# A change to a kernel

A Trainium2 kernel in raw Bass. Each change is traced through the code before it is run; then its result is given, and at the end why.

## The inputs

From the reference program:

~~~python
D_MODEL = 1024
BATCH = 1
SEQ = 512
DEPTH = 1
DEC_BATCH = 1
DEC_SEQ = 32
PAST_LEN = 128
CHUNK = 64
Q_BLOCK = 128
H_A = 8
DH_A = 64
WA = H_A * DH_A
H_B = 8
DK_B = 64
DV_B = 128
QK_B = H_B * DK_B
V_B = H_B * DV_B
CONV_W = 4
CONV_DIM = 2 * QK_B + V_B
N_GROUPS = 4
EXPERTS_PER_GROUP = 8
N_EXPERTS = N_GROUPS * EXPERTS_PER_GROUP
TOP_K = 2
D_EXPERT = 512
MOE_BLOCK = 128
EPS = 1e-6
IN_SPLITS = (WA, WA, WA, H_A, QK_B, QK_B, V_B, H_B, H_B, V_B, D_MODEL, D_MODEL)
D_IN = 3 * WA + H_A + 2 * QK_B + V_B + 2 * H_B + V_B + 2 * D_MODEL
kernel_name = "fox_gdn_hier_moe_streaming_step"
_drawn_inputs = setup_inputs
def setup_inputs(seed: int = 0) -> dict:
    key = jax.random.key(seed)
    ks = jax.random.split(key, 32)
    f32 = jnp.float32
    L = DEPTH
    def nrm(k, shape, scale):
        return jax.random.normal(k, shape, f32) * scale
    def gain(k, shape):
        return 1.0 + 0.05 * jax.random.normal(k, shape, f32)
    dt = jnp.exp(jax.random.uniform(ks[13], (L, H_B), f32, math.log(0.001), math.log(0.1)))
    return {
        "x_prompt": nrm(ks[0], (BATCH, SEQ, D_MODEL), 1.0),
        "x_sample": nrm(ks[1], (DEC_BATCH, DEC_SEQ, D_MODEL), 1.0),
        "cache_fox_k": nrm(ks[2], (L, DEC_BATCH, PAST_LEN, H_A, DH_A), 1.0),
        "cache_fox_v": nrm(ks[3], (L, DEC_BATCH, PAST_LEN, H_A, DH_A), 1.0),
        "cache_fox_logf": jax.nn.log_sigmoid(1.0 + jax.random.normal(ks[4], (L, DEC_BATCH, PAST_LEN, H_A), f32)),
        "state_gdn": nrm(ks[5], (L, DEC_BATCH, H_B, DK_B, DV_B), 0.1),
        "state_gdn_conv": nrm(ks[6], (L, DEC_BATCH, CONV_W - 1, CONV_DIM), 1.0),
        "g_mix": gain(ks[7], (L, D_MODEL)),
        "w_in": nrm(ks[8], (L, D_MODEL, D_IN), D_MODEL ** -0.5),
        "b_f": 1.0 + 0.1 * jax.random.normal(ks[9], (L, H_A), f32),
        "g_qnorm": gain(ks[10], (L, DH_A)),
        "g_knorm": gain(ks[11], (L, DH_A)),
        "w_conv": nrm(ks[12], (L, CONV_W, CONV_DIM), CONV_W ** -0.5),
        "a_log": jnp.log(jax.random.uniform(ks[14], (L, H_B), f32, 1.0, 16.0)),
        "dt_bias": dt + jnp.log(-jnp.expm1(-dt)),
        "g_onorm": gain(ks[15], (L, DV_B)),
        "b_gate": nrm(ks[16], (L, 2 * D_MODEL), 0.1),
        "w_br_a": nrm(ks[17], (L, WA, D_MODEL), WA ** -0.5),
        "w_br_b": nrm(ks[18], (L, V_B, D_MODEL), V_B ** -0.5),
        "w_out": nrm(ks[19], (L, D_MODEL, D_MODEL), D_MODEL ** -0.5),
        "g_ffn": gain(ks[20], (L, D_MODEL)),
        "w_grp": nrm(ks[21], (L, D_MODEL, N_GROUPS), D_MODEL ** -0.5),
        "b_grp": nrm(ks[22], (L, N_GROUPS), 0.01),
        "w_exp": nrm(ks[23], (L, D_MODEL, N_EXPERTS), D_MODEL ** -0.5),
        "b_exp": nrm(ks[24], (L, N_EXPERTS), 0.01),
        "w_e1": nrm(ks[25], (L, N_EXPERTS, D_MODEL, D_EXPERT), D_MODEL ** -0.5),
        "w_e3": nrm(ks[26], (L, N_EXPERTS, D_MODEL, D_EXPERT), D_MODEL ** -0.5),
        "w_e2": nrm(ks[27], (L, N_EXPERTS, D_EXPERT, D_MODEL), D_EXPERT ** -0.5),
    }
def setup_inputs(seed=0):
    import zlib
    import numpy as np
    out = dict(_drawn_inputs(seed))
    spreads = {}
    factors = {'b_grp': 2.777, 'b_exp': 4.275}
    for name, (base, spread) in spreads.items():
        noise = np.random.default_rng([zlib.crc32(name.encode()), seed]).standard_normal(out[name].shape)
        drawn = base * np.exp(spread * noise) if base else spread * noise
        out[name] = __import__('jax').numpy.asarray(drawn.astype(out[name].dtype))
    for name, factor in factors.items():
        out[name] = (out[name] * factor).astype(out[name].dtype)
    return out
~~~

## The kernel

This version passes the check below. Parts that the changes do not touch are left out, as marked.

~~~python
from contextlib import ExitStack
import concourse.bass as bass
from concourse import mybir
DT = mybir.dt
F32, F32R, I32, U32 = DT.float32, DT.float32r, DT.int32, DT.uint32
ALU = mybir.AluOpType
ACT = mybir.ActivationFunctionType
AX = mybir.AxisListType
D = 1024
KD = D // 128
NS, NP = 32, 512
NT = NS + NP
HALF = NT // 2
TILES = [(0, NS)] + [(NS + 128 * i, 128) for i in range(NP // 128)]
# ... lines 15 to 41 left out
C_GB = C_GA + D
# ... lines 43 to 47 left out
class Marks:
    def __init__(self, sem, names):
        self.sem, self.at, self.made = sem, {n: i + 1 for i, n in enumerate(names)}, 0
    def mark(self, ins, name):
        self.made += 1
        assert self.at[name] == self.made, (name, self.at[name], self.made)
# ... lines 54 to 57 left out
    def __init__(self, eng, sem, start=0):
        self.eng, self.sem, self.n = eng, sem, start
# ... lines 60 to 95 left out
    def sem(self, name, ctx=None):
        s = self.nc.alloc_semaphore(name=name)
        if ctx is None:
            self.stage_sems.append(s)
        return s
# ... lines 101 to 114 left out
def build(nc, ins, outs):
    k = Kernel(nc, ins, outs)
    k.chains = {}
    with k.top:
        for which in ("vector", "scalar"):
# ... lines 120 to 124 left out
        k.table = nc.dram_tensor("token_rows", [NT, D], F32).ap()
        k.ytok = nc.dram_tensor("choice_rows", [4 * NT, D // 2], F32).ap()
# ... lines 127 to 132 left out
        rows = k.top.enter_context(ExitStack())
        with ExitStack() as mixer:
# ... lines 135 to 141 left out
            with ExitStack() as k.stream_ctx:
# ... lines 143 to 173 left out
                k.x = k.sb("x_rows", [128, 5, D], F32, rows)
# ... lines 175 to 178 left out
def start(k):
# ... lines 180 to 197 left out
    x = k.sb("x_in", [128, 5, D], F32, k.stage)
    k.junk = k.sb("nt_sq", [128, D], F32, k.stage)
    stat = k.sb("nt_stat", [128, 3, 5], F32, k.stage)
    xn = k.sb("nt_xn", [128, 2, D], F32, k.stage)
    g_mix = k.sb("g_mix_rows", [128, D], F32, k.stage)
    junk, rt, rr = k.junk, stat[:, 1], stat[:, 2]
# ... lines 204 to 206 left out
    gain, zeroed = k.sem("nt_gain"), k.sem("nt_zeroed")
    rms = k.sem("nt_rms")
    normed = k.sem("nt_normed")
    moved = k.sem("nt_moved")
    hi_done = k.sem("nt_hi")
    lo_done = k.sem("nt_lo")
    with nc.Block() as block:
        @block.vector
        def _(v):
# ... lines 216 to 231 left out
            def normalise(t):
                c0, n = TILES[t]
                v.wait_ge(rms, t + 1)
                c(nc.vector.reciprocal(rr[0:n, t:t + 1], rt[0:n, t:t + 1]))
                if t >= 2:
                    v.wait_ge(moved, t - 1)
                nc.vector.scalar_tensor_tensor(out=xn[0:n, t % 2, :], in0=x[0:n, t, :], scalar=rr[0:n, t:t + 1],
                                               in1=g_mix[0:n, :], op0=ALU.mult, op1=ALU.mult).then_inc(normed, 1)
# ... lines 240 to 242 left out
            for t, (c0, n) in enumerate(TILES):
                if t + 2 < 5:
                    normalise(t + 2)
                for b in range(2):
                    v.wait_ge(hi_done, 2 * t + b + 1)
                    nc.vector.tensor_tensor(k.xlo[:, 4 * b:4 * b + 4, c0:c0 + n],
                                            k.bank[4 + 2 * (t % 2) + b][:, 0:4 * n].rearrange("p (k n) -> p k n", k=4),
                                            k.xhi[:, 4 * b:4 * b + 4, c0:c0 + n].bitcast(F32),
                                            ALU.subtract).then_inc(lo_done, 1)
        @block.gpsimd
        def _(g):
# ... lines 254 to 258 left out
            g.memset(k.first_stream.raw[:, 0], 0.0).then_inc(zeroed, 1)
# ... lines 260 to 278 left out
        def _(sp):
            for t, (c0, n) in enumerate(TILES):
                src = i["x_sample"][0] if t == 0 else i["x_prompt"][0, 128 * (t - 1):128 * t, :]
                sp.dma_start(x[0:n, t, :], src).then_inc(x_loaded[t], 16)
                if t == 0:
                    sp.dma_start(g_mix[:], i["g_mix"].broadcast_to([128, D])).then_inc(gain, 16)
            sp.wait_ge(zeroed, 1)
# ... lines 286 to 307 left out
        def _(a):
            c = k.chain(a, "scalar")
            a.wait_ge(early, 1)
            def squares(t):
                c0, n = TILES[t]
                a.wait_ge(x_loaded[t], 16)
                c(nc.scalar.activation(junk[0:n, :], x[0:n, t, :], ACT.Square, accum_out=stat[0:n, 0, t:t + 1]))
                nc.scalar.activation(rt[0:n, t:t + 1], stat[0:n, 0, t:t + 1], ACT.Sqrt, bias=k.eps[0:n, :],
                                     scale=1.0 / D).then_inc(rms, 1)
            def high(t):
                c0, n = TILES[t]
                a.wait_ge(moved, t + 1)
                for b in range(2):
                    nc.scalar.activation(k.xhi[:, 4 * b:4 * b + 4, c0:c0 + n],
                                         k.bank[4 + 2 * (t % 2) + b][:, 0:4 * n].rearrange("p (k n) -> p k n", k=4),
                                         ACT.Copy).then_inc(hi_done, 1)
# ... lines 324 to 334 left out
        def _(pe):
            pe.wait_ge(ints, 1)
            for t, (c0, n) in enumerate(TILES):
                pe.wait_ge(normed, t + 1)
                if t >= 2:
                    pe.wait_ge(lo_done, 2 * (t - 1))
                for d in range(KD):
                    last = nc.tensor.transpose(k.bank[4 + 2 * (t % 2) + d // 4][:, (d % 4) * n:(d % 4) * n + n],
                                               xn[0:n, t % 2, 128 * d:128 * d + 128], k.ident[0:n, 0:n])
                last.then_inc(moved, 1)
# ... lines 345 to 352 left out
    k.rows = {"x": (k.xhi, k.xlo)}
# ... lines 354 to 357 left out
class Stream:
# ... lines 359 to 374 left out
        before = sum(1 for j in range(c) if self.emptier[j] == self.emptier[c])
# ... lines 376 to 390 left out
    def split_hi(self, a, c):
# ... lines 392 to 395 left out
        self.k.nc.scalar.activation(self.whi[:, c % OPS, 0:nk, :], self.raw[:, c % RAWS, 0:nk, :], ACT.Copy)\
# ... lines 397 to 437 left out
def w_in_cols(k, c0, n=128):
    return k.i["w_in"][0].rearrange("(k p) n -> p k n", p=128)[:, :, c0:c0 + n]
def convolved_projections(k):
# ... lines 441 to 445 left out
    with ExitStack() as ctx:
# ... lines 447 to 455 left out
        logged, rows, turned, copied = (k.sem("sm_" + n) for n in ("logged", "rows", "turned", "copied"))
# ... lines 457 to 468 left out
        with nc.Block() as block:
# ... lines 470 to 492 left out
            def _(pe):
                for d in range(KD):
                    s.part(pe, 0, 1, d)
                for c in range(NCC):
                    s.product(pe, c + 1)
                    if c == 4:
                        pe.wait_ge(rows, 1)
                        for t, (c0, n) in enumerate(TILES):
                            out = k.bank[5][0:NS, 0:96] if t == 0 else k.bank[4][:, 96 * (t - 1):96 * t]
                            last = nc.tensor.transpose(out, k.sT[:, c0:c0 + n], k.ident[0:96, 0:96])
                        last.then_inc(turned, 1)
# ... lines 504 to 508 left out
            def _(a):
# ... lines 510 to 514 left out
                c_(nc.scalar.activation(k.sm_coef[64:72, :], k.sm_coef[64:72, :], ACT.Copy, scale=-1.0))
                c_(nc.scalar.activation(k.gq[:], k.gq[:], ACT.Copy, scale=DH ** -0.5))
                s.split_hi(a, LEAD)
                for c in range(NCC):
# ... lines 519 to 522 left out
                    nc.scalar.activation(cin[:, c % 2, 3:3 + NS], s.bank(c + 1, 0)[:, 0:NS], ACT.Copy)
                    nc.scalar.activation(cin[:, c % 2, 6 + NS:6 + HALF], s.bank(c + 1, 0)[:, NS:HALF], ACT.Copy)\
# ... lines 525 to 527 left out
                    nc.scalar.activation(cin[:, c % 2, 6 + HALF:6 + NT], s.bank(c + 1, 1)[:, 0:HALF], ACT.Copy)\
# ... lines 529 to 539 left out
            def _(v):
# ... lines 541 to 553 left out
                for c in range(NCC):
# ... lines 555 to 559 left out
                    if c == 5:
                        v.wait_ge(turned, 1)
# ... lines 562 to 581 left out
class Norms:
    def __init__(self, k, name, items, sq, rt, pairs):
        self.k, self.items, self.sq, self.rt, self.pairs = k, items, sq, rt, pairs
        self.nsq, self.nrt, self.npairs = sq.shape[1], rt.shape[1], len(pairs)
        self.squared, self.summed, self.logged, self.rooted, self.scaled = (
            k.sem(f"{name}_{n}") for n in ("squared", "summed", "logged", "rooted", "scaled"))
    def square(self, g, j):
        T, c = self.items[j][0:2]
# ... lines 590 to 592 left out
        self.k.nc.gpsimd.tensor_tensor(self.sq[:, j % self.nsq, :], T[:, c, :], T[:, c, :], ALU.mult).then_inc(self.squared, 1)
    def sums(self, pe, group):
        for j in group:
            pe.wait_ge(self.squared, j + 1)
# ... lines 597 to 628 left out
    def scale(self, v, group):
        for j in group:
            T, c, f = self.items[j][0:3]
            v.wait_ge(self.rooted, j + 1)
            self.k.nc.vector.scalar_tensor_tensor(out=T[:, c, :], in0=T[:, c, :], scalar=f, in1=self.rt[:, j % self.nrt, :],
                                                  op0=ALU.mult, op1=ALU.mult).then_inc(self.scaled, 1)
def delta_net(k):
# ... lines 636 to 640 left out
    tiles = lambda r: [0] * 4 if r == 0 else [1, 2, 3, 4]
    width = lambda r: NS if r == 0 else 128
    rows = lambda a: slice(64 * a, 64 * a + 64)
# ... lines 644 to 652 left out
    with ExitStack() as ctx:
# ... lines 654 to 680 left out
        sem = lambda name: k.sem("g_" + name)
# ... lines 682 to 686 left out
        zeroed, unit, blocks_in, solved, flipped, back = (sem(n) for n in ("zeroed", "unit", "blocks_in", "solved", "flipped", "back"))
# ... lines 688 to 708 left out
        before, after = lambda t: S[:, (t + 1) % 2], lambda t: S[:, t % 2]
# ... lines 710 to 716 left out
        with nc.Block() as block:
            @block.sync
            def _(sp):
# ... lines 720 to 746 left out
                for r in range(1, 5):
                    for w, made, rows_out, gone in ((0, mt_m, k.mt_rows, mt_out), (1, at_m, k.at_rows, at_out)):
                        for a in A:
                            made.wait(sp, (r, a))
# ... lines 751 to 766 left out
                sp.wait_ge(zeroed, 2)
# ... lines 768 to 791 left out
            def _(pe):
# ... lines 793 to 798 left out
                for t, (c0, n) in enumerate(TILES):
# ... lines 800 to 807 left out
                def score(r):
# ... lines 809 to 815 left out
                    for u in P4:
                        for a in A:
                            h, c = heads(r, a)[u], cols(tiles(r)[u])
# ... lines 819 to 836 left out
                    for u in P4:
                        for a in A:
                            h, c = heads(r, a)[u], cols(tiles(r)[u])
# ... lines 840 to 1028 left out
            def _(v):
# ... lines 1030 to 1053 left out
                for r in R:
                    w = width(r)
                    for a in A:
# ... lines 1057 to 1059 left out
                        for u in P4:
                            h, t, o = heads(r, a)[u], tiles(r)[u], slice(u * w, u * w + w)
# ... lines 1062 to 1132 left out
            def _(s):
                act = nc.scalar.activation
                def keep(name):
                    for c, h in fill.halves(name):
# ... lines 1137 to 1141 left out
                        act(dst, s_.bank(c, h)[:, 0:HALF], ACT.Copy if i < 4 else ACT.Silu).then_inc(s_.emptied_of(c), 1)
# ... lines 1143 to 1155 left out
                for r in R:
                    w = width(r)
                    for a in A:
# ... lines 1159 to 1161 left out
                        for u in P4:
                            h, t, o = heads(r, a)[u], tiles(r)[u], slice(u * w, u * w + w)
# ... lines 1164 to 1176 left out
                def keep_values(t, b):
                    w = width(t)
                    vT.wait(s, (t, b))
                    vgot.mark(act(vt[0:w, 512 * b:512 * b + 512], J[0:w, :], ACT.Copy), (t, b))
                def keep_inner(t):
                    w = width(t)
                    wsum.wait(s, t)
                    wgot.mark(act(inner(t)[:, :, 0:w], J[:, 0:4 * w].rearrange("p (u n) -> p u n", u=4), ACT.Copy, scale=-1.0), t)
                def keep_out(t):
                    w = width(t)
                    for a in A:
                        osum.wait(s, (t, a))
                        out.mark(act(k.yb[:, a::2, cols(t)], O[a][:, 0:4 * w].rearrange("p (u n) -> p u n", u=4), ACT.Copy),
# ... lines 1190 to 1216 left out
                for t in chunks:
                    low_m.wait(s, t)
                    lowa_c.mark(act(low[0:64], B[0][0:64, 0:256].rearrange("p (u n) -> p u n", u=8), ACT.Copy), t)
                    lowb_c.mark(act(low[64:128], B[1][64:128, 0:256].rearrange("p (u n) -> p u n", u=8), ACT.Copy), t)
# ... lines 1221 to 1223 left out
                    cross_c.mark(act(cross[64:128], B[4][64:128].rearrange("p (u n) -> p u n", u=8), ACT.Copy), t)
# ... lines 1225 to 1237 left out
            def _(g):
# ... lines 1239 to 1250 left out
                gp.memset(Xs[:], 0.0).then_inc(zeroed, 1)
                gp.memset(Xt[:], 0.0).then_inc(zeroed, 1)
# ... lines 1253 to 1333 left out
def head_rows(k):
# ... lines 1335 to 1352 left out
    with nc.Block() as block:
        @block.sync
        def _(sp):
# ... lines 1356 to 1361 left out
            for t, (c0, n) in enumerate(TILES):
# ... lines 1363 to 1380 left out
        def _(pe):
# ... lines 1382 to 1384 left out
            def turn(t, bank, src, turned, copied):
                c0, n = TILES[t]
                if t >= 2:
                    pe.wait_ge(copied, t - 1)
                for c in range(4):
                    last = nc.tensor.transpose(bank[t % 2][0:n, 128 * c:128 * c + 128], src[:, c, c0:c0 + n], k.ident[:])
                last.then_inc(turned, 1)
# ... lines 1392 to 1467 left out
        def _(a):
# ... lines 1469 to 1474 left out
            def keep_values(t):
                n = TILES[t][1]
                a.wait_ge(tv, t + 1)
                nc.scalar.activation(vt[0:n, t, :], bv[t % 2][0:n, :], ACT.Copy).then_inc(vc, 1)
            def high(h):
                a.wait_ge(gate, h + 1)
                nc.scalar.activation(k.ybh[:, h, :], k.yb[:, h, :], ACT.Copy).then_inc(hi, 1)
            c = k.chain(a, "scalar")
            c(nc.scalar.activation(k.bgate[:], k.bgate[:], ACT.Copy, scale=0.5))
# ... lines 1484 to 1506 left out
def fox_heads(k):
# ... lines 1508 to 1524 left out
    masked, bias, biasc, score, biased, probs, scaled, turned, turnedc, out, outh, outl = (
        k.sem("f_" + n) for n in ("masked", "bias", "biasc", "score", "biased", "probs", "scaled", "turned", "turnedc",
                                  "out", "outh", "outl"))
    low_heads = k.sem("f_low_heads")
    S, T, O, Z = k.bank[2:4], k.bank[4:6], k.bank[6], k.bank[7]
    sides = [(a, f) for a in A for f in (slice(0, SK), slice(SK, NK))]
    with nc.Block() as block:
        @block.gpsimd
        def _(g):
            def mask(j):
# ... lines 1535 to 1537 left out
                if 0 < t < 4:
                    g.wait_ge(biased, j)
# ... lines 1540 to 1556 left out
        def _(pe):
# ... lines 1558 to 1568 left out
            def scores(j):
                p, t = items[j]
                n, nk, blocks = sizes(t)
                c0 = TILES[t][0]
                if j >= 1:
                    pe.wait_ge(biased, j)
                for a in A:
                    b = slice(64 * a, 64 * a + 64)
                    keys = kTs[b, p, :] if t == 0 else fT[b, 4 + p, NS:NS + nk]
                    last = nc.tensor.matmul(S[a][0:n, 0:nk], fT[b, p, c0:c0 + n], keys, start=True, stop=True)
                last.then_inc(score, 1)
            def turn(j):
# ... lines 1581 to 1585 left out
                for a in A:
                    for i, (m0, mn) in enumerate(blocks):
                        last = nc.tensor.transpose(T[a][0:mn, i * n:i * n + n], pr[0:n, j % 2, a, m0:m0 + mn], k.ident[0:n, 0:n])
                last.then_inc(turned, 1)
# ... lines 1590 to 1616 left out
        def _(v):
# ... lines 1618 to 1628 left out
            def biases(j):
# ... lines 1630 to 1633 left out
                if j >= 2:
                    v.wait_ge(turned, j - 1)
# ... lines 1636 to 1641 left out
                nc.vector.tensor_scalar(st[0:n, 1, 2 * j:2 * j + 2], st[0:n, 0, 2 * j:2 * j + 2], -1.0, None, ALU.mult)\
                    .then_inc(biased, 1)
# ... lines 1644 to 1652 left out
            def low(j):
                p, t = items[j]
                c0, n = TILES[t]
                v.wait_ge(outh, j + 1)
                nc.vector.tensor_tensor(k.yal[:, p, c0:c0 + n], O[:, 0:n],
                                        k.yah[:, p, c0:c0 + n].bitcast(F32), ALU.subtract).then_inc(outl, 1)
# ... lines 1659 to 1668 left out
        def _(a):
# ... lines 1670 to 1677 left out
            def spread(p, i):
                x, f = sides[i]
                a.wait_ge(bias, 4 * p + i + 1)
                if p >= 2 and i == 0:
                    a.wait_ge(biased, 5 * (p - 1))
                nc.scalar.activation(ncb[:, p % 2, x, f], Z[:, 0:f.stop - f.start], ACT.Copy).then_inc(biasc, 1)
            def exps(j):
                p, t = items[j]
                n, nk, blocks = sizes(t)
                a.wait_ge(biased, j + 1)
# ... lines 1688 to 1692 left out
            def copy(j):
                p, t = items[j]
                n, nk, blocks = sizes(t)
                a.wait_ge(turned, j + 1)
                if j >= 1:
                    a.wait_ge(out, j)
                for x in A:
                    if t == 0:
                        nc.scalar.activation(pT[:, x, 0:n], T[x][:, 0:n], ACT.Copy)
                        last = nc.scalar.activation(pT[0:NS, x, n:2 * n], T[x][0:NS, n:2 * n], ACT.Copy)
                    else:
                        last = nc.scalar.activation(pT[:, x, 0:nk], T[x][:, 0:nk], ACT.Copy)
                last.then_inc(turnedc, 1)
            def high(j):
                p, t = items[j]
                c0, n = TILES[t]
                a.wait_ge(out, j + 1)
                nc.scalar.activation(k.yah[:, p, c0:c0 + n], O[:, 0:n], ACT.Copy).then_inc(outh, 1)
# ... lines 1711 to 1723 left out
def mixed_rows(k):
# ... lines 1725 to 1730 left out
    with nc.Block() as block:
# ... lines 1732 to 1758 left out
        def _(a):
            for c in range(KD):
# ... lines 1761 to 1771 left out
                nc.scalar.activation(mp[:, :, 0, c, :], prompt(c), ACT.Copy, scale=0.5)
                nc.scalar.activation(ms[:, 0, c, :], tmp[:, c % 2, 0:NS], ACT.Copy, scale=0.5).then_inc(high, 1)
# ... lines 1774 to 1795 left out
class OutStream:
# ... lines 1797 to 1812 left out
    def split_hi(self, a, j):
# ... lines 1814 to 1816 left out
        self.k.nc.scalar.activation(self.whi[:, j % KD, :], self.raw[:, j % KD, :], ACT.Copy).then_inc(self.hi, 1)
# ... lines 1818 to 1839 left out
ROW0 = [NP] + [128 * t for t in range(4)]
NL = 8 + NE
def expert_tensors(k):
    nc, ctx = k.nc, k.experts
    sem = lambda name: k.sem(name, ctx)
# ... lines 1845 to 1847 left out
    for s in range(2):
        k.w1.append(k.sb(f"e_w1_{s}", [128, KD, FE], F32, k.rings))
        k.w3.append(k.sb(f"e_w3_{s}", [128, KD, FE], F32, k.rings))
        k.w2.append(k.sb(f"e_w2_{s}", [128, FE // 128, D], F32, k.rings))
# ... lines 1852 to 1854 left out
    k.w2.append(k.over(f"e_w2_{s}", [128, FE // 128, D], F32, "late", 2 * size))
    k.w1.append(k.over("e_w1_3", [128, KD, FE], F32, "late", 3 * size))
    k.w3.append(k.sb("e_w3_3", [128, KD, FE], F32, k.rings, high=True))
    k.halves = k.table.rearrange("t (two n) -> (t two) n", two=2)
    k.rest, k.begun, k.front = [sem(f"rest{i}") for i in range(3)], sem("b_begun"), [sem(f"front{i}") for i in range(2)]
    k.router_loaded, k.turned, k.copied = (sem(n) for n in ("router_loaded", "b_turned", "b_copied"))
    k.idx = k.sb("slot_token", [128, NB], I32, ctx)
    k.dst = k.sb("slot_target", [128, NB], I32, ctx)
    k.eid = k.sb("more_expert", [1, MORE], I32, ctx)
    k.nmore = k.sb("more_blocks", [1, 1], I32, ctx)
    k.wt = k.sb("token_weight", [128, 5, 2], F32, ctx)
    keep = lambda name, *dims: k.sb("c_" + name, [128] + list(dims), F32, ctx)
    k.lg, k.gm, k.em8, k.rank = keep("logits", 5, NL), keep("gmax", 5, 8), keep("emax", 5, 8), keep("rank", 2, 5)
    k.oh, k.iota, k.token, k.total = keep("oh", 2, 5, NE), keep("iota", NE), keep("token", 5), keep("total", NE)
    k.slots, k.half = keep("slots", 2 * SLOTS), keep("half", 2)
    k.last_tabled, k.cleared = sem("last_tabled"), sem("b_cleared")
    k.gain = k.sb("g_ffn_runs", [128, KD], F32, ctx)
    k.xn, k.xg = keep("xn", D), k.sb("b_rows", [128, RING, D // 2], F32, ctx)
    k.first_oh = k.over("c_first_oh", [128, 5, SLOTS], F32, "b_rows")
    k.sb("b_work", [128, D], F32, ctx)
    k.xT = k.over("b_xT", [128, KD, SLOTS], F32, "b_work")
    k.hm = k.over("b_hidden", [128, FE // 2], F32, "b_work", 4 * KD * SLOTS)
    k.hT = k.over("b_hiddenT", [128, 2, 128], F32, "b_work", 4 * KD * SLOTS + 2 * FE)
    k.xn_s = [k.over("c_xn_sample0", [128, D // 2], F32, "late", 16 * KD * FE),
              k.over("c_xn_sample1", [128, D // 2], F32, "b_work", 4 * KD * SLOTS)]
    k.joined = sem("b_joined")
    k.early = lambda name, *dims, dt=F32: k.within("c_" + name, [128] + list(dims), dt, "e_w3_3", size)
    k.wr, k.br, k.gcol = k.early("w_router", KD, NL), k.early("b_router", NL), k.early("g_ffn_cols", KD)
def load_router(k, sp):
    with k.nc.allow_non_contiguous_dma(reason="router columns"):
        for dst, src in ((k.wr[:, :, 0:GROUPS], k.i["w_grp"][0].rearrange("(k p) n -> p k n", p=128)),
                         (k.wr[:, :, 8:], k.i["w_exp"][0].rearrange("(k p) n -> p k n", p=128)),
                         (k.gcol[:], k.i["g_ffn"][0].rearrange("(k p) -> p k", p=128)),
                         (k.br[:, 0:GROUPS], k.i["b_grp"].broadcast_to([128, GROUPS])),
                         (k.br[:, 8:], k.i["b_exp"].broadcast_to([128, NE])),
                         (k.gain[:], k.i["g_ffn"][0].rearrange("(p k) -> p k", k=KD))):
            sp.dma_start(dst, src).then_inc(k.router_loaded, 16)
def expert_matrix(k, name, e):
    src = k.i[name]
    return src[0, e] if isinstance(e, int) else src[0, bass.ds(e, 1)].rearrange("o r n -> (o r) n")
def load_weights(k, sp, name, tiles, loaded, e, slot):
    src = expert_matrix(k, name, e).rearrange("(p k) n -> p (k n)", p=128)
    sp.dma_start(tiles[slot][:].rearrange("p k n -> p (k n)"), src).then_inc(loaded[slot], 16)
def load_up(k, sp, e, slot):
    load_weights(k, sp, "w_e1", k.w1, k.w1_loaded, e, slot)
    load_weights(k, sp, "w_e3", k.w3, k.w3_loaded, e, slot)
def load_half(k, sp, name, tile, part, e, loaded):
    src = expert_matrix(k, name, e).rearrange("(p k) n -> p (k n)", p=128)
    half = slice(2048 * part, 2048 * part + 2048)
    sp.dma_start(tile[:].rearrange("p k n -> p (k n)")[:, half], src[:, half]).then_inc(loaded, 16)
def load_down_half(k, sp, e, slot, part, loaded):
    src = expert_matrix(k, "w_e2", e).rearrange("(a p b) n -> p a (b n)", a=2, p=128)
    sp.dma_start(k.w2[slot][:].rearrange("p (a b) n -> p a (b n)", a=2)[:, part], src[:, part]).then_inc(loaded, 16)
def load_down(k, sp, e, slot):
    src = expert_matrix(k, "w_e2", e).rearrange("(a p b) n -> p a (b n)", a=2, p=128)
    sp.dma_start(k.w2[slot][:].rearrange("p (a b) n -> p a (b n)", a=2), src).then_inc(k.w2_loaded[slot], 16)
# ... lines 1911 to 1917 stand in the diff
    both, run, tmp = T("both", 3, NE), T("run", 2, NE), T("tmp", NE)
    r1, b1 = [T(f"rank_oh{j}", 2 * SLOTS) for j in range(2)], T("blk_oh", 2, NE)
    made, padded, zeroed, based, weighed, added0, added1, squared, rms, tabled, turned, moved, scored, biased, chosen, \
        counted, ranked, listed, projected, columns, inverted, k.picked, k.normed = (k.sem("c_" + n) for n in (
            "made", "padded", "zeroed", "based", "weighed", "added0", "added1", "squared", "rms", "tabled", "turned", "moved",
            "scored", "biased", "chosen", "counted", "ranked", "listed", "projected", "columns", "inverted", "picked", "normed"))
    sums = both[:, 0:2, :].rearrange("p a e -> p (a e)")
    other, scaled = T("first_other", SLOTS), T("first_scaled", 1)
    k.tabled, placed = tabled, k.sem("c_placed")
    P, TA, TB, L, C, S = k.bank[0:2], k.bank[2], k.bank[3], k.bank[4:6], k.bank[6], k.bank[7]
    slot = lambda i: i % 2 if i < 4 else 2
    tiles = [(i, t, TILES[t][0], TILES[t][1]) for i, t in enumerate(ORDER)]
    def on_sync(sp):
        for j in (2 * KD - 2, 2 * KD - 1):
            o.load(sp, j)
        sp.wait_ge(padded, 2)
        load_router(k, sp)
        for e in range(2):
            load_up(k, sp, e, e)
            load_down(k, sp, e, e)
        sp.wait_ge(projected, 2)
        load_weights(k, sp, "w_e1", k.w1, k.w1_loaded, 2, 2)
        sp.wait_ge(projected, 4)
        load_weights(k, sp, "w_e3", k.w3, k.w3_loaded, 2, 2)
        sp.wait_ge(projected, 5)
        load_down(k, sp, 2, 2)
# ... lines 1944 to 1949 stand in the diff
        g.memset(k.br[:], NEG).then_inc(padded, 1)
        g.iota(iN[:], pattern=[[1, NE]], base=0, channel_multiplier=0).then_inc(made, 1)
        g.iota(sN[:].rearrange("p (a g r) -> p a g r", a=2, r=SPREAD), pattern=[[0, 2], [1, SLOTS // SPREAD], [SLOTS // SPREAD, SPREAD]],
               base=0, channel_multiplier=0).then_inc(made, 1)
        g.iota(token_i[:], pattern=[[256, 5]], base=-256 - 2 * NT, channel_multiplier=2).then_inc(made, 1)
        g.wait_ge(made, 3)
# ... lines 1956 to 1968 stand in the diff
            m = 2 * i + h
            a.wait_ge(turned, m + 1)
            if m >= 3:
                a.wait_ge(scored, m - 2)
            nc.scalar.activation(xT[m % 3][:, :, 0:n], bank[:, 0:4 * n].rearrange("p (k n) -> p k n", k=4), ACT.Copy)\
                .then_inc(moved, 1)
        c = k.chain(a, "scalar")
        for j in (2 * KD - 2, 2 * KD - 1):
            o.split_hi(a, j)
        a.wait_ge(zeroed, 1)
        for i, t, c0, n in tiles:
            a.wait_ge(added0, i + 1)
            nc.scalar.activation(junk[0:n, :], k.x[0:n, t, 0:512], ACT.Square, accum_out=s0[0:n, t:t + 1]).then_inc(squared, 1)
            a.wait_ge(squared, i + 1)
        move(0, tiles[0][3], 0, TA)
        for s in range(1, RING):
            nc.scalar.activation(k.xg[:, s, :], k.striu[:, 0:1].broadcast_to([128, D // 2]), ACT.Copy).then_inc(k.cleared, 1)
        a.wait_ge(based, 1)
        for i, t, c0, n in tiles:
            if i >= 1:
                move(i, n, 0, TA)
            a.wait_ge(added1, i + 1)
            c(nc.scalar.activation(junk[0:n, :], k.x[0:n, t, 512:], ACT.Square, accum_out=s1[0:n, t:t + 1]))
            nc.scalar.activation(rt[0:n, t:t + 1], s1[0:n, t:t + 1], ACT.Sqrt, bias=s0[0:n, t:t + 1],
# ... lines 1993 to 2009 stand in the diff
                pe.wait_ge(added0, 5 if i == 0 else i + 1)
            else:
                pe.wait_ge(added1, i + 1)
            if i >= 1:
                pe.wait_ge(moved, 2 * i + h - 1)
            for d in range(4):
                last = nc.tensor.transpose(bank[:, d * n:d * n + n], k.x[0:n, t, 512 * h + 128 * d:512 * h + 128 * d + 128],
                                           k.ident[0:n, 0:n])
            last.then_inc(turned, 1)
        def score(i, n, h):
            pe.wait_ge(moved, 2 * i + h + 1)
            if h == 0:
                pe.wait_ge(weighed, 1)
                if i >= 2:
                    pe.wait_ge(biased, i - 1)
            for d in range(4):
                last = nc.tensor.matmul(L[i % 2][0:n, 0:NL], xT[(2 * i + h) % 3][:, d, 0:n], k.wr[:, 4 * h + d, :],
                                        start=(h == 0 and d == 0), stop=(h == 1 and d == 3))
            last.then_inc(scored, 1)
        def count(i, n):
            pe.wait_ge(chosen, i + 1)
            if i >= 1:
                pe.wait_ge(ranked, i)
                nc.tensor.matmul(C[0:n, 0:NE], k.ones[:, 0:n], run[:, i % 2, :], start=True, stop=False)
            nc.tensor.matmul(C[0:n, 0:NE], k.striu[0:n, 0:n], both[0:n, slot(i), :], start=(i == 0), stop=True).then_inc(counted, 1)
        def place(i, n):
            pe.wait_ge(ranked, i + 1)
            for j in range(2):
                at = 2 * NE * (i == 4) + NE * j
                last = nc.tensor.matmul(S[:, at:at + NE], r1[j][0:n, :], b1[0:n, j, :],
                                        start=(i in (0, 4) and j == 0), stop=(i >= 3 and j == 1))
            last.then_inc(listed, 1)
        def first_rows(i):
            t, n = tiles[i][1], tiles[i][3]
            pe.wait_ge(columns, i + 1)
            for h in range(2):
                last = nc.tensor.matmul(TA[64 * h:64 * h + 64, :], k.first_oh[0:n, t, :], k.x[0:n, t, 512 * h:512 * h + 512],
                                        start=(i == 0), stop=(i == 4))
            if i == 4:
                last.then_inc(placed, 1)
        def project(i, chunks):
            if i >= 2:
                pe.wait_ge(added1, i - 1)
            return o.second_half(pe, P[i % 2], tiles[i][1], i == 0, chunks)
        project(0, range(KD)).then_inc(projected, 1)
        for i, t, c0, n in tiles:
            turn(i, t, n, 0, TA)
            if i < 4:
                project(i + 1, range(KD // 2))
            if i >= 1:
                count(i - 1, tiles[i - 1][3])
            score(i, n, 0)
            turn(i, t, n, 1, TB)
            if i == 0:
                project(1, range(KD // 2, KD)).then_inc(projected, 1)
            if 1 <= i < 4:
                place(i - 1, tiles[i - 1][3])
# ... lines 2067 to 2069 left out
        place(3, tiles[3][3])
        first_rows(0)
        first_rows(1)
        count(4, tiles[4][3])
        pe.wait_ge(chosen, 6)
# ... lines 2075 to 2077 left out
        place(4, tiles[4][3])
    def on_vector(v):
        c = k.chain(v, "vector")
        V.memset(s0[:], 0.0).then_inc(zeroed, 1)
# ... lines 2082 to 2092 left out
        for i, t, c0, n in tiles:
            V.tensor_tensor(k.x[0:n, t, 0:512], k.x[0:n, t, 0:512], k.bank[2 + t][0:n, :], ALU.add).then_inc(added0, 1)
        v.wait_ge(made, 4)
# ... lines 2096 to 2099 left out
        V.tensor_tensor(k.wr[:], k.wr[:], k.gcol[:].unsqueeze(2).broadcast_to([128, KD, NL]), ALU.mult).then_inc(weighed, 1)
        v.wait_ge(squared, 5)
        V.tensor_scalar(s0[:], s0[:], 1.0 / D, EPS, ALU.mult, ALU.add).then_inc(based, 1)
        def ranks(i):
            t, n = tiles[i][1], tiles[i][3]
# ... lines 2105 to 2121 left out
        for i, t, c0, n in tiles:
            rows = slice(0, n)
            v.wait_ge(projected, i + 1)
            V.tensor_tensor(k.x[rows, t, 512:], k.x[rows, t, 512:], P[i % 2][rows, :], ALU.add).then_inc(added1, 1)
            if i >= 1:
                ranks(i - 1)
            v.wait_ge(rms, i + 1)
            V.reciprocal(rr[rows, t:t + 1], rt[rows, t:t + 1]).then_inc(inverted, 1)
            v.wait_ge(inverted, i + 1)
            v.wait_ge(scored, 2 * i + 2)
            V.scalar_tensor_tensor(out=k.lg[rows, t, :], in0=L[i % 2][rows, 0:NL], scalar=rr[rows, t:t + 1],
                                   in1=k.br[rows, :], op0=ALU.mult, op1=ALU.add).then_inc(biased, 1)
            v.wait_ge(biased, i + 1)
# ... lines 2135 to 2147 left out
            V.tensor_tensor(both[rows, slot(i), :], k.oh[rows, 0, t, :], k.oh[rows, 1, t, :], ALU.add).then_inc(chosen, 1)
            v.wait_ge(chosen, i + 1)
# ... lines 2150 to 2152 left out
            else:
                op.then_inc(chosen, 1)
# ... lines 2155 to 2160 left out
        v.wait_ge(placed, 1)
# ... lines 2162 to 2168 left out
def expert_blocks(k):
# ... lines 2170 to 2175 left out
    to = k.sb("b_target", [128, 1], I32, ctx)
    spare = k.sb("b_spare", [SLOTS, 4], F32, ctx)
    xg = k.xg
    xT, hm, hT = k.xT, k.hm, k.hT
    y = k.over("b_y", [128, D // 2], F32, "late", 16 * KD * FE)
    T = lambda name, *dims: k.sb("m_" + name, [128] + list(dims), F32, ctx)
    which, second, target = T("sums", 2 * NE), T("second", NE), T("target", NE)
    gd, e2, gs, wa = T("gdiff", 5, GROUPS), T("e2", 5), T("gsum", 5), T("wa", 5)
    full, ov, oi, ob = T("full", further - 1), T("over", NE), T("cum", 2, NE), T("before", NE)
    obr, q, s_ = T("obr", 10), T("q", 10), T("s", 10)
# ... lines 2186 to 2189 left out
    blk, more, tv = T("blk", 10), T("more", 10), T("tokens", 2, 5)
# ... lines 2191 to 2194 left out
    nothing = k.over("b_nothing", [128, D // 2], F32, "c_xn", 2 * D)
    ohw = T("last_weight", 2, 5)
    other = k.over("m_other", [128, 2 * SLOTS], F32, "c_xn", past)
    b1 = k.over("m_blk_oh", [128, 10, MORE], F32, "c_xn", past)
    cmpj, ejf = k.over("m_cmpj", [128, MORE, NE], F32, "c_xn"), T("ejf", MORE)
    names = ("index", "first", "up", "silu", "hidden", "hturned", "hcopied", "down", "out")
    turned, copied = k.turned, k.copied
# ... lines 2202 to 2204 left out
    blank, blanked, weighed, last_made, last_turned, last_kept, last_in, finished = (k.sem("m_" + n) for n in (
        "blank", "blanked", "weighed", "last_made", "last_turned", "last_kept", "last_in", "finished"))
# ... lines 2207 to 2210 left out
    S, M, X = k.bank[7], k.bank[6], (k.bank[0], k.bank[5])
# ... lines 2212 to 2214 left out
    def fetch(g, b, half, n, prev):
        wait(g, turned, prev + 1)
# ... lines 2217 to 2248 left out
    def products(pe, b, u, nu, d2, nd, half, m, own=False, ahead=None, halves=False):
        if own:
            turn(pe, b, half, m).then_inc(turned, 1)
        pe.wait_ge(copied, 2 * b + 1)
        wait(pe, hidden, b)
        for bank, w, loaded, made in ((1, k.w1, k.w1_loaded, first), (2, k.w3, k.w3_loaded, up)):
# ... lines 2255 to 2257 left out
            for d in range(KD):
# ... lines 2259 to 2262 left out
                for a in range(2):
                    last = nc.tensor.matmul(k.bank[bank][sl[a], 0:FH], xT[:, d, :], w[u][:, d, FH * a:FH * a + FH],
# ... lines 2265 to 2267 left out
            last.then_inc(made, 1)
        if ahead is not None:
            turn(pe, b + 1, *ahead).then_inc(turned, 1)
# ... lines 2271 to 2284 left out
    def scalar_part(a, b, u, nu, d2, nd, half, m, own=False, ahead=None, halves=False):
# ... lines 2286 to 2290 left out
        nc.scalar.activation(y[:], k.bank[4][:], ACT.Copy).then_inc(out, 1)
    def columns(v, b, a):
        if a == 0:
            v.wait_ge(turned, b + 1)
            wait(v, up, b)
        f = slice(4 * a, 4 * a + 4)
        nc.vector.tensor_tensor(xT[:, f], X[a][:, 0:4 * SLOTS].rearrange("p (k s) -> p k s", k=4),
# ... lines 2298 to 2345 left out
    yrows = k.over("y_rows", [128, 5, 2, D], F32, "late", 6 * KD * FE)
    whole = k.ytok.rearrange("(m two) n -> m (two n)", two=2)
    def load_rows(eng):
        eng.wait_ge(all_in, 1)
        for m, t in enumerate(ORDER):
            for j in range(2):
                c0, rows = NT * j + ROW0[t], TILES[t][1]
                eng.dma_start(yrows[0:rows, t, j, :], whole[c0:c0 + rows, :]).then_inc(k.got[2 * m + j], 16)
    END = [k.bank[5:7], [k.bank[7], k.bank[0]], k.bank[1:3], k.bank[3:5], k.bank[5:7]]
    def on_sync(sp):
# ... lines 2356 to 2392 left out
        for m, t in enumerate(ORDER):
            c0, rows = TILES[t]
# ... lines 2395 to 2399 left out
    def on_gpsimd(g):
        g.wait_ge(k.last_tabled, 32)
# ... lines 2402 to 2434 left out
    def on_tensor(pe):
        def beside(b):
            if b == NE - 2:
                pe.wait_ge(last_made, 1)
                for t, (c0, n) in enumerate(TILES):
# ... lines 2440 to 2451 left out
        turn_first().then_inc(turned, 1)
# ... lines 2453 to 2455 left out
        pe.wait_ge(weighed, 1)
# ... lines 2457 to 2475 left out
    def on_scalar(a):
        a.wait_ge(k.last_tabled, 32)
# ... lines 2478 to 2480 left out
        def beside(b):
            if b == NE - 2:
                a.wait_ge(last_turned, 1)
                nc.scalar.activation(last_rows[:, 1:5, :], k.bank[6][:].rearrange("p (t n) -> p t n", t=4), ACT.Copy)
                nc.scalar.activation(last_rows[:, 0, 0:NS], k.bank[7][:, 0:NS], ACT.Copy).then_inc(last_kept, 1)
                for t in ORDER[2:]:
                    n = TILES[t][1]
                    last = nc.scalar.activation(weigh[0:n, t, 0:n], k.ident[0:n, 0:n], ACT.Copy, scale=k.wt[0:n, t, 1:2])
                last.then_inc(weighed, 1)
        run_blocks(a, scalar_part, beside)
    def on_vector(v):
# ... lines 2492 to 2519 left out
            if b == 2:
                c(V.tensor_tensor(tmp[:], k.oh[:].rearrange("p j t e -> p (j t) e"),
                                  ob[:].unsqueeze(1).broadcast_to([128, 10, NE]), ALU.mult))
                c(V.tensor_reduce(obr[:], tmp[:], AX.X, ALU.add))
                c(V.tensor_tensor(cmpq[:], pairs(k.rank[:]).unsqueeze(2).broadcast_to([128, 10, further - 1]),
                                  full[:].unsqueeze(1).broadcast_to([128, 10, further - 1]), ALU.is_ge))
                c(V.tensor_reduce(q[:], cmpq[:], AX.X, ALU.add))
                c(V.scalar_tensor_tensor(out=s_[:], in0=q[:], scalar=-float(SLOTS), in1=pairs(k.rank[:]),
                                         op0=ALU.mult, op1=ALU.add))
                c(V.scalar_tensor_tensor(out=blk[:], in0=q[:], scalar=-1.0, in1=obr[:], op0=ALU.add, op1=ALU.add))
                c(V.tensor_scalar(more[:], q[:], 0.5, None, ALU.is_gt))
                c(V.tensor_tensor(tv[:], more[:].rearrange("p (j t) -> p j t", j=2),
                                  k.token[:].unsqueeze(1).broadcast_to([128, 2, 5]), ALU.mult))
            def ranked(j):
                return V.tensor_tensor(r1[:], k.slots[:].unsqueeze(1).broadcast_to([128, 5, 2 * SLOTS]),
                                       s_[:, 5 * j:5 * j + 5].unsqueeze(2).broadcast_to([128, 5, 2 * SLOTS]), ALU.is_equal)
            if b == 3:
                c(V.tensor_tensor(b1[:], k.iota[:, 0:MORE].unsqueeze(1).broadcast_to([128, 10, MORE]),
                                  blk[:].unsqueeze(2).broadcast_to([128, 10, MORE]), ALU.is_equal))
                c(V.tensor_tensor(b1[:], b1[:], pairs(tv[:]).unsqueeze(2).broadcast_to([128, 10, MORE]), ALU.mult))
                ranked(0).then_inc(coded, 1)
            if b == 5:
                v.wait_ge(listed, 1)
                ranked(1).then_inc(coded, 1)
            if b == 6:
                v.wait_ge(listed, 2)
                c(V.tensor_tensor(cmpj[:], oi[:, 1].unsqueeze(1).broadcast_to([128, MORE, NE]),
                                  k.iota[:, 0:MORE].unsqueeze(2).broadcast_to([128, MORE, NE]), ALU.is_le))
                c(V.tensor_reduce(ejf[:], cmpj[:], AX.X, ALU.add))
                c(V.tensor_copy(k.eid[:], ejf[0:1, :]))
                V.memset(nothing[:], 0.0).then_inc(blank, 1)
                c(V.tensor_copy(which[:, 0:2 * MORE], M[:, 0:2 * MORE]))
                V.scalar_tensor_tensor(out=k.idx[:, NE:], in0=which[:, 0:MORE], scalar=k.half[:, 0:1],
                                       in1=which[:, MORE:2 * MORE], op0=ALU.add, op1=ALU.add)
                c(aim(which, MORE, k.dst[:, NE:]))
                V.tensor_copy(k.nmore[:], oi[0:1, 1, NE - 1:NE]).then_inc(planned, 1)
            if b in (NE - 4, NE - 3):
                if b == NE - 4:
                    v.wait_ge(blanked, 16)
                    c(V.tensor_tensor(ohw[:], k.oh[:, :, :, NE - 1], k.wt[:].rearrange("p t j -> p j t"), ALU.mult))
                for t in range(3) if b == NE - 4 else range(3, 5):
                    V.tensor_scalar(last_oh[:, t, :], k.slots[:], k.rank[:, 0, t:t + 1], ohw[:, 0, t:t + 1],
                                    ALU.is_equal, ALU.mult)
                    c(V.tensor_scalar(other[:], k.slots[:], k.rank[:, 1, t:t + 1], ohw[:, 1, t:t + 1],
                                      ALU.is_equal, ALU.mult))
                    last = V.tensor_tensor(last_oh[:, t, :], last_oh[:, t, :], other[:], ALU.add)
                    if t < 4:
                        c(last)
                    else:
                        last.then_inc(last_made, 1)
        columns(v, 0, 0)
        columns(v, 0, 1)
        V.tensor_tensor(gd[:], k.lg[:, :, 0:GROUPS], k.gm[:, :, 0:1].broadcast_to([128, 5, GROUPS]), ALU.subtract)
        V.tensor_tensor(e2[:], k.em8[:, :, 1], k.em8[:, :, 0], ALU.subtract).then_inc(diffs, 1)
        c(V.tensor_copy(which[:], S[:, 0:2 * NE]))
        c(V.tensor_tensor(which[:], which[:], S[:, 2 * NE:4 * NE], ALU.add))
        aim(which, NE, k.dst[:, 0:NE]).then_inc(targets, 1)
        v.wait_ge(k.tabled, 64)
        run_blocks(v, vector_part, beside)
        def add_choice(m, j, before):
            t = ORDER[m]
            rows = TILES[t][1]
            v.wait_ge(k.got[2 * m + j], 16)
            if before:
                v.wait_ge(added, before)
            V.scalar_tensor_tensor(out=k.x[0:rows, t, :], in0=yrows[0:rows, t, j, :], scalar=k.wt[0:rows, t, j:j + 1],
                                   in1=k.x[0:rows, t, :], op0=ALU.mult, op1=ALU.add).then_inc(added, 1)
        def finish(m):
            t = ORDER[m]
            rows = TILES[t][1]
            v.wait_ge(last_in, m + 1)
            v.wait_ge(added, 2 * m + 2 if m < 2 else m + 3)
            for a in range(2):
                f = slice(512 * a, 512 * a + 512)
                V.tensor_tensor(k.x[0:rows, t, f], k.x[0:rows, t, f], END[m][a][0:rows, :], ALU.add).then_inc(finished, 1)
        for m in range(2):
            add_choice(m, 0, 0)
            add_choice(m, 1, 2 * m + 1)
        add_choice(2, 0, 0)
        finish(0)
        finish(1)
        add_choice(3, 0, 0)
        finish(2)
        add_choice(4, 0, 0)
        finish(3)
        finish(4)
    return on_sync, on_gpsimd, on_scalar, on_tensor, on_vector
def choices_and_experts(k):
    choices, experts = project_and_choose(k), expert_blocks(k)
    with k.nc.Block() as block:
        @block.sync
        def _(sp):
            choices[0](sp)
            experts[0](sp)
        @block.gpsimd
        def _(g):
            choices[1](g)
            experts[1](g)
        @block.scalar
        def _(a):
            choices[2](a)
            experts[2](a)
        @block.tensor
        def _(pe):
            choices[3](pe)
            experts[3](pe)
        @block.vector
        def _(v):
            choices[4](v)
            experts[4](v)
_INS = ["x_prompt", "x_sample", "cache_fox_k", "cache_fox_v", "cache_fox_logf", "state_gdn", "state_gdn_conv", "g_mix",
        "w_in", "b_f", "g_qnorm", "g_knorm", "w_conv", "a_log", "dt_bias", "g_onorm", "b_gate", "w_br_a", "w_br_b",
        "w_out", "g_ffn", "w_grp", "b_grp", "w_exp", "b_exp", "w_e1", "w_e3", "w_e2"]
_OUTS = {"y_p": (1, NP, D), "y_s": (1, NS, D)}
for _s, _n in (("p", NP), ("s", NS)):
# ... lines 2635 to 2651 left out
~~~

## The check

Each version is built for the chip and then run in the instruction-level simulator with its race detector on. The run must end, and the outputs must be finite and agree with the reference within bounds. A version can fail by a data race, a semaphore race, a deadlock, NaN or inf, wrong values, a read of memory that it has not written, or a refusal by the build. The simulator fills memory that was never written with NaN and refuses most reads of bytes that still belong to an earlier tile.

## Change 1, to the kernel above

~~~diff
--- before.py
+++ after.py
@@ -1911,7 +1911,7 @@
 def project_and_choose(k):
     nc, o = k.nc, k.out_stream
     V, T = nc.vector, k.early
-    xn, xn_s, junk, xT = k.xn, k.xn_s, k.xn_s[1], [T(f"xT{m}", 4, 128) for m in range(3)]
+    xn, xn_s, junk, xT = [k.xn, T("xn_odd", D)], k.xn_s, k.xn_s[1], [T(f"xT{m}", 4, 128) for m in range(3)]
     s0, s1, rt, rr = T("sum0", 5), T("sum1", 5), T("root", 5), T("rms", 5)
     iN, sN, token_i = T("iota_i", NE, dt=I32), T("slot_i", 2 * SLOTS, dt=I32), T("token_i", 5, dt=I32)
     gi, gf, pen, em, ei, ef = T("gidx", 8, dt=U32), T("gsel", 1), T("penalty", GROUPS), T("em", NE), T("eidx", 8, dt=U32), T("esel", 2)
@@ -1944,6 +1944,7 @@
         load_weights(k, sp, "w_e1", k.w1, k.w1_loaded, 3, 3)
         sp.wait_ge(k.normed, 5)
         sp.wait_ge(k.picked, 1)
+        sp.wait_ge(tabled, 16 * 4)
         load_weights(k, sp, "w_e3", k.w3, k.w3_loaded, 3, 3)
     def on_gpsimd(g):
         g.memset(k.wr[:], 0.0).then_inc(padded, 1)
@@ -1956,13 +1957,9 @@
         g.iota(token_i[:, 0:1], pattern=[[0, 1]], base=2 * NP - 2 * NT, channel_multiplier=2).then_inc(made, 1)
         for j in (2 * KD - 2, 2 * KD - 1):
             o.split_lo(g, j)
-        for i, t, c0, n in tiles:
+        for i, t, c0, n in tiles[0:4]:
             g.wait_ge(k.normed, i + 1)
-            if i < 4:
-                g.dma_start(k.table[ROW0[t]:ROW0[t] + n, :], xn[0:n, :]).then_inc(tabled, 16)
-            else:
-                for h in range(2):
-                    g.dma_start(k.table[ROW0[t]:ROW0[t] + n, 512 * h:512 * h + 512], xn_s[h][0:n, :]).then_inc(k.last_tabled, 16)
+            g.dma_start(k.table[ROW0[t]:ROW0[t] + n, :], xn[i % 2][0:n, :]).then_inc(tabled, 16)
         g.wait_ge(tabled, 64)
     def on_scalar(a):
         def move(i, n, h, bank):
@@ -1993,17 +1990,20 @@
                                  scale=1.0 / D).then_inc(rms, 1)
             move(i, n, 1, TB)
             a.wait_ge(inverted, i + 1)
-            if 1 <= i < 4:
-                a.wait_ge(tabled, 16 * i)
+            if 2 <= i < 4:
+                a.wait_ge(tabled, 16 * (i - 1))
             rows = k.x[0:n, t, :].rearrange("n (p k) -> n p k", k=KD)
             if i < 4:
-                nc.scalar.activation(xn[0:n, :].rearrange("n (k p) -> n p k", k=KD), rows, ACT.Copy,
+                nc.scalar.activation(xn[i % 2][0:n, :].rearrange("n (k p) -> n p k", k=KD), rows, ACT.Copy,
                                      scale=rr[0:n, t:t + 1]).then_inc(k.normed, 1)
             else:
                 for h in range(2):
                     last = nc.scalar.activation(xn_s[h][0:n, :].rearrange("n (k p) -> n p k", k=4), rows[:, :, 4 * h:4 * h + 4],
                                                 ACT.Copy, scale=rr[0:n, t:t + 1])
                 last.then_inc(k.normed, 1)
+                a.wait_ge(k.normed, 5)
+                for h in range(2):
+                    a.dma_start(k.table[ROW0[t]:ROW0[t] + n, 512 * h:512 * h + 512], xn_s[h][0:n, :]).then_inc(k.last_tabled, 16)
     def on_tensor(pe):
         def turn(i, t, n, h, bank):
             if h == 0:
~~~

### Trace

1. The hunks in order.
   - `xn` becomes a pair `[k.xn, T("xn_odd", D)]`. The new tile is [128, 1024] F32 carved by `k.early` inside `e_w3_3`.
   - `on_sync`: one more `sp.wait_ge(tabled, 16 * 4)` before the load of `w3` slot 3.
   - `on_gpsimd`: the loop covers only `tiles[0:4]`, its DMA reads `xn[i % 2]`, and the two last-tile DMAs are gone.
   - `on_scalar`: the wait changes from `tabled >= 16*i` for i = 1..3 to `tabled >= 16*(i-1)` for i = 2, 3. The activation writes `xn[i % 2]`. For i = 4 there is a `normed >= 5` wait followed by two DMAs that increment `k.last_tabled`.

2. Does `xn_odd` fit? The host tile `e_w3_3` is [128, KD, FE] F32. `load_half` splits KD*FE = 4096 columns into two runs of 2048, so it holds 16384 bytes per partition. The `k.early` tiles in bytes:
   - `wr` 1280, `br` 160, `gcol` 32: 1472.
   - `xn_odd` 4096: 5568.
   - three `xT` of 2048: 11712.
   - `s0, s1, rt, rr` 80: 11792.
   - `iN` 128, `sN` 512, `token_i` 20: 12452.
   - `gi` 32, `gf` 4, `pen` 16, `em` 128, `ei` 32, `ef` 8: 12672.
   - `both` 384, `run` 256, `tmp` 128: 13440.
   - `r1` 1024, `b1` 256: 14720.
   - `other` 256, `scaled` 4: 14980.

   About 1400 bytes remain, which covers modest padding of some two dozen tiles. The body of `within` is left out. Nothing printed points to a refusal.

3. Can the load of `w3` slot 3 land on `xn_odd` while a DMA still reads it? Odd trips i = 1 and 3 read it, on the second and fourth `tabled` DMAs. `sp.wait_ge(tabled, 16 * 4)` needs 64, the whole of four DMAs at 16 each, so all four have finished. The writes to it end before `normed` 5, which sync also awaits. This is closed by the added wait.

4. Are bytes of `xn_odd` read before being written? At i = 1 the activation writes rows 0..n under `xn[1]`, `.then_inc(k.normed, 1)` follows, and gpsimd waits `normed >= 2` before its DMA reads the same rows. Trip 3 repeats this with `normed >= 4`. No unwritten read appears.

5. Do the last-tile DMAs keep their order on the scalar queue? Both halves are activations, the second increments `normed` to 5, and `a.wait_ge(k.normed, 5)` precedes `a.dma_start`. The Trainium skill says a semaphore attached to the engine instruction fires on completion and that ScalarE is strict FIFO, so both halves are written. Each DMA reads `xn_s[h]` from SBUF and writes DRAM, plain F32, which the activation queue may issue. `k.last_tabled` reaches 32. Its printed waits, at the head of the expert `on_gpsimd` and `on_scalar`, both ask for the full 32, so neither relies on a partial count. The rewriting of `xn_s[0]` through `y` happens on scalar after that wait. This part holds.

6. Does removing the last-tile trip from gpsimd drop an order? Gpsimd no longer waits `normed >= 5`. Its fetch side starts after `g.wait_ge(tabled, 64)` and `g.wait_ge(k.last_tabled, 32)`, and the second implies `normed` was 5. The reads of `k.table` stay behind all six writes.

7. Now the reuse of `xn[0]` and `xn[1]`. The old code, run by hand:
   - i = 0 writes `xn`, and DMA 0 is issued at `normed` 1.
   - i = 1 on scalar waits `tabled >= 16` before writing. DMA 1 cannot be issued before `normed` 2, which follows that wait.
   - So when the wait for 16 is examined, only DMA 0 can have incremented `tabled`. Likewise 32 and 48 are each met with a single DMA in flight.

8. The new code:
   - i = 0 has no wait, writes `xn[0]`, `normed` 1. Gpsimd issues DMA 0 with +16 on `tabled`.
   - i = 1 has no wait (the condition is `2 <= i < 4`), writes `xn[1]`, `normed` 2. Gpsimd issues DMA 1 with +16 on the same `tabled`. Between the two issues gpsimd executes only `g.wait_ge(k.normed, 2)`.
   - i = 2 on scalar: `a.wait_ge(tabled, 16)`, then the activation overwrites `xn[0]`, which DMA 0 reads.

   The question is whether 16 means DMA 0 is done. Other waits lie between i = 1 and i = 2 on scalar (`added1`, `inverted`, `turned`, `scored`), but none of them depends on `tabled`, so none makes DMA 0 finish before DMA 1 begins.

9. The Trainium skill says a DMA's 16 increments come from engines that finish independently. It adds that two DMAs in flight sharing one semaphore can pass a wait for the earlier one through the later one's early increments. DMA 0 at 12 and DMA 1 at 4 gives 16. The wait at i = 2 can thus be met by different sets of increments, while part of DMA 0 may still be reading `xn[0]`. Being on the same gpsimd queue does not help, since completion across the engines is not ordered.

10. The wait at i = 3 for `tabled >= 32` has the same form. DMA 2 may be issued at `normed` 3 while DMA 1 is still in flight, so 32 can be reached with DMA 1 incomplete, and `xn[1]` is then overwritten. The waits for 64 count the full total and are sound.

11. Other outcomes: no cycle arises, since sync's new wait depends on gpsimd DMAs that depend only on scalar and `normed`, and sync has nothing later that those need. Any overwrite of `xn[0]` under DMA 0 is a consequence of the ambiguous count. Two concurrent DMAs on `tabled` with an intermediate threshold is present on every schedule by structure, so a semaphore race is the forecast. A report of the resulting data race on `xn[0]` is the nearest alternative.

Verdict before the run: it fails with a semaphore race (chance of passing: 8 in 100).

### Result

The version failed with a semaphore race.

~~~text
SemaphoreRace: Activation (I-9056) waits for semaphore $172 c_tabled >= 16, which can be met by Pool (I-8683) (incremented it to 16) and also by Pool (I-8685) (incremented it to 32): on hardware the wait may pass after either.
~~~

## Trying a fix

Step 9 found this, and step 10 its twin: Activation I-9056 is the i = 2 wait, Pool I-8683 and I-8685 are DMAs 0 and 1. The repair must order each DMA after its predecessor's increments; gpsimd can, leaving every total of 64 unchanged.

~~~diff
--- before.py
+++ after.py
@@ -1960,4 +1960,6 @@
         for i, t, c0, n in tiles[0:4]:
             g.wait_ge(k.normed, i + 1)
+            if i >= 1:
+                g.wait_ge(tabled, 16 * i)
             g.dma_start(k.table[ROW0[t]:ROW0[t] + n, :], xn[i % 2][0:n, :]).then_inc(tabled, 16)
         g.wait_ge(tabled, 64)
~~~

With the gpsimd wait, DMA i is issued only after all 16 * i earlier increments, so the counts 16 and 32 on scalar each name finished DMAs. Scalar may still fill the other buffer during a DMA. No cycle appears: each new wait needs only DMAs already issued. The remaining risk is a fault hidden behind the first, in the space of `xn_odd` or the moved last-tile DMAs, where the printed waits look complete. Chance of passing: 88 in 100.

The patched version passed the check.

The run confirms that `g.wait_ge(tabled, 16 * i)` cures the fault at the i = 2 wait and at its twin at i = 3, and the check finds no second fault behind it; the patched version was not run on a chip. It adds more order than the two buffers need: the table DMAs now run one at a time, so their overlap is given up. So the repair need not order each DMA after its predecessor, as the try said it must: a semaphore for each buffer, with the waits for 64 split between the two, is another repair.

## Why change 1 failed

The rule is in the Trainium skill's DMA page: the engines of a DMA post their increments independently, so two DMAs in flight on one semaphore can fill each other's counts. A wait for the earlier one's count is sound where the later one's increments are ordered after the wait, or after the increments that the wait counts; in change 1 those of DMA 1 are ordered after neither. Before the change, scalar's wait on `tabled` at i = 1 came ahead of the activation that lets gpsimd issue the next DMA.

By that page a chip is exposed too: the i = 2 activation may overwrite `xn[0]` while DMA 0 still reads it, putting wrong rows in `k.table`. The failing version was not run on one.

The trace in hindsight. The forecast was right, and by the cause in the message. Steps 8 and 9 decided it, and both hold. Step 11 says too much with "on every schedule": DMA 0 may land before DMA 1 is issued, and what the code fixes is only that nothing orders the two. Step 2 rested on the left-out body of `within`; the patched version keeps `xn_odd`, and its passing run settles that the tile fits. The ambiguity at i = 3 in step 10 is not named by the message, but it follows by the same rule, and the patched version closes it with the same wait. The passing run also leaves the scalar-issued DMAs of step 5 without objection in the simulator.

To carry over. When a wait between successive DMAs is relaxed, as where a single buffer becomes a pair, check whether two DMAs can now be in flight on one semaphore whose waits use intermediate counts. Either give each in-flight slot its own semaphore, or let the wait count the full total of the DMAs that can be in flight, or order the later DMA's increments after such a wait or after the increments that the wait counts.
